# A change to a kernel

A Trainium2 kernel in raw Bass. Each change is traced through the code before it is run; then its result is given, and at the end why.

## The inputs

From the reference program:

~~~python
D_MODEL = 1024
BATCH = 1
SEQ = 256
DEPTH = 2
CHUNK = 64
D_MIX = D_MODEL
D_POOL = D_MIX // 2
POOL_WINDOWS = (2, 4, 8, 16)
N_POOL_GROUPS = len(POOL_WINDOWS)
POOL_GROUP = D_POOL // N_POOL_GROUPS
D_MLSTM = D_MIX - D_POOL
N_MLSTM_HEADS = 4
MLSTM_HEAD_DIM = D_MLSTM // N_MLSTM_HEADS
CONV_WIDTH = 4
D_IN = D_POOL + 4 * D_MLSTM + 2 * N_MLSTM_HEADS
D_FF_DENSE = ((8 * D_MODEL // 3 + 127) // 128) * 128
N_EXPERTS = 8
TOP_K = 2
D_FF_EXPERT = 7 * D_MODEL // 2
N_DENSE_LAYERS = (DEPTH + 1) // 2
N_MOE_LAYERS = DEPTH // 2
ALPHA = (2 * DEPTH) ** 0.25
BETA = (8 * DEPTH) ** -0.25
LN_EPS = 1e-5
kernel_name = "hybrid_pool_mlstm_moe_deepnorm"
_drawn_inputs = setup_inputs
def setup_inputs(seed: int = 0) -> dict:
    key = jax.random.key(seed)
    ks = jax.random.split(key, 24)
    f32 = jnp.float32
    H = N_MLSTM_HEADS
    nrm = lambda k, shape, scale: jax.random.normal(k, shape, f32) * scale
    x = nrm(ks[0], (BATCH, SEQ, D_MODEL), 1.0)
    w_in = nrm(ks[1], (DEPTH, D_MODEL, D_IN), D_MODEL ** -0.5)
    gate_bias0 = jnp.concatenate([jnp.zeros((H,), f32), jnp.linspace(3.0, 6.0, H, dtype=f32)])
    b_gates = gate_bias0[None, :] + nrm(ks[2], (DEPTH, 2 * H), 0.1)
    conv_w = nrm(ks[3], (DEPTH, CONV_WIDTH, 2 * D_MLSTM), CONV_WIDTH ** -0.5)
    conv_b = nrm(ks[4], (DEPTH, 2 * D_MLSTM), 0.02)
    pool_w = nrm(ks[5], (DEPTH, N_POOL_GROUPS, POOL_GROUP, POOL_GROUP), POOL_GROUP ** -0.5)
    pool_scale = 1.0 + nrm(ks[6], (DEPTH, D_POOL), 0.1)
    mlstm_g = 1.0 + nrm(ks[7], (DEPTH, D_MLSTM), 0.1)
    w_out = nrm(ks[8], (DEPTH, D_MIX, D_MODEL), BETA * D_MIX ** -0.5)
    ln1_g = 1.0 + nrm(ks[9], (DEPTH, D_MODEL), 0.05)
    ln1_b = nrm(ks[10], (DEPTH, D_MODEL), 0.02)
    ln2_g = 1.0 + nrm(ks[11], (DEPTH, D_MODEL), 0.05)
    ln2_b = nrm(ks[12], (DEPTH, D_MODEL), 0.02)
    wg_dense = nrm(ks[13], (N_DENSE_LAYERS, D_MODEL, D_FF_DENSE), D_MODEL ** -0.5)
    wu_dense = nrm(ks[14], (N_DENSE_LAYERS, D_MODEL, D_FF_DENSE), D_MODEL ** -0.5)
    wd_dense = nrm(ks[15], (N_DENSE_LAYERS, D_FF_DENSE, D_MODEL), BETA * D_FF_DENSE ** -0.5)
    w_router = nrm(ks[16], (N_MOE_LAYERS, D_MODEL, N_EXPERTS), D_MODEL ** -0.5)
    b_router = nrm(ks[17], (N_MOE_LAYERS, N_EXPERTS), 0.01)
    wg_exp = nrm(ks[18], (N_MOE_LAYERS, N_EXPERTS, D_MODEL, D_FF_EXPERT), D_MODEL ** -0.5)
    wu_exp = nrm(ks[19], (N_MOE_LAYERS, N_EXPERTS, D_MODEL, D_FF_EXPERT), D_MODEL ** -0.5)
    wd_exp = nrm(ks[20], (N_MOE_LAYERS, N_EXPERTS, D_FF_EXPERT, D_MODEL), BETA * D_FF_EXPERT ** -0.5)
    return {"x": x, "w_in": w_in, "b_gates": b_gates, "conv_w": conv_w, "conv_b": conv_b,
            "pool_w": pool_w, "pool_scale": pool_scale, "mlstm_g": mlstm_g, "w_out": w_out,
            "ln1_g": ln1_g, "ln1_b": ln1_b, "ln2_g": ln2_g, "ln2_b": ln2_b,
            "wg_dense": wg_dense, "wu_dense": wu_dense, "wd_dense": wd_dense,
            "w_router": w_router, "b_router": b_router,
            "wg_exp": wg_exp, "wu_exp": wu_exp, "wd_exp": wd_exp}
def setup_inputs(seed=0):
    import zlib
    import numpy as np
    out = dict(_drawn_inputs(seed))
    spreads = {}
    factors = {'conv_b': 8.0, 'b_router': 18.616}
    for name, (base, spread) in spreads.items():
        noise = np.random.default_rng([zlib.crc32(name.encode()), seed]).standard_normal(out[name].shape)
        drawn = base * np.exp(spread * noise) if base else spread * noise
        out[name] = __import__('jax').numpy.asarray(drawn.astype(out[name].dtype))
    for name, factor in factors.items():
        out[name] = (out[name] * factor).astype(out[name].dtype)
    return out
~~~

## The kernel

This version passes the check below. Parts that the changes do not touch are left out, as marked.

~~~python
from contextlib import ExitStack
import numpy as np
import concourse.bass as bass
from concourse import mybir
F32 = mybir.dt.float32
F32R = mybir.dt.float32r
I32 = mybir.dt.int32
ALU = mybir.AluOpType
ACT = mybir.ActivationFunctionType
AX_X = mybir.AxisListType.X
P = 128
T = 256
TT = T // P
D = 1024
DK = D // P
HALF = 512
LAYERS = 2
# ... lines 18 to 26 left out
F_EXP = 3584
# ... lines 28 to 33 left out
EXP_BLOCKS = len(EXP_WIDTH)
# ... lines 35 to 41 left out
MAX_OVER = 4
MAX_ITEMS = E + MAX_OVER
PAIRS = E // 2
UNIT = 2048
RAW = 6
# ... lines 47 to 51 left out
MIXER_UNITS = len(MIXER_KINDS)
# ... lines 53 to 55 left out
ITEM_UNITS = 3 * F_EXP * D // (P * UNIT)
PAIR_UNITS = 2 * ITEM_UNITS
# ... lines 58 to 70 left out
        before = (b - 1) % EXP_BLOCKS
# ... lines 72 to 77 left out
LATE = 2 * block_units(EXP_BLOCKS - 1)
# ... lines 79 to 82 left out
DENSE_UNITS = len(DENSE_ORDER)
MIXER_UNIT0 = [0, MIXER_UNITS + DENSE_UNITS]
DENSE_UNIT0 = MIXER_UNITS
MOE_UNIT0 = 2 * MIXER_UNITS + DENSE_UNITS
# ... lines 87 to 103 left out
        after = {b: v for v, b in down_a.items()}, {b: v for v, b in down_b.items()}
# ... lines 105 to 117 left out
RING = 9
# ... lines 119 to 132 left out
class Steps:
    def __init__(self, eng, sem, base=0):
        self.eng, self.sem, self.base, self.n = eng, sem, base, 0
    def add(self, ins):
        ins.then_inc(self.sem, 1)
        self.n += 1
    def wait(self):
        self.eng.wait_ge(self.sem, self.base + self.n)
    def then(self, ins):
        self.add(ins)
        self.wait()
def build(nc, x, w_in, b_gates, conv_w, conv_b, pool_w, pool_scale, mlstm_g, w_out, ln1_g, ln1_b, ln2_g, ln2_b,
          wg_dense, wu_dense, wd_dense, w_router, b_router, wg_exp, wu_exp, wd_exp, consts, out):
    with ExitStack() as ctx:
        def sb(name, shape, dt=F32):
            return ctx.enter_context(nc.sbuf_tensor(name, shape, dt))
        def sem(name):
            return ctx.enter_context(nc.semaphore(name))
        raw = sb("raw", [P, RAW, UNIT])
        w_hi = sb("w_hi", [P, HIGH, UNIT], F32R)
        w_lo = sb("w_lo", [P, SPLIT, UNIT], F32R)
        tokens = sb("tokens", [P, TT, D])
        work = sb("work", [P, TT, D])
        x_hi = sb("x_hi", [P, DK, T], F32R)
        x_lo = sb("x_lo", [P, DK, T], F32R)
        XG, EH = DK * P, EBLK
        parts = sb("parts", [P, 3 * (XG + EH) + EBLK + TT * P + P + TT * NARROW], F32R)
        cst = sb("cst", [P, C_END])
        par = sb("par", [P, 160])
        gate_w = sb("gate_w", [P, LAYERS, DK, 32 + HEADS])
        gate_raw = sb("gate_raw", [P, LAYERS, DK, 2 * HEADS])
        gate_b = sb("gate_b", [P, LAYERS])
        pool_ws = sb("pool_ws", [P, GROUPS, DH])
        rout_w = sb("rout_w", [P, DK, E])
        rout_b = sb("rout_b", [P, E])
        small = sb("small", [P, 2])
        stats = sb("stats", [P, TT, 2, 6])
        mv = sb("mv", [P, TT, 2])
        rstd = sb("rstd", [P, TT, 2])
        ARENA = 9080
        arena = sb("arena", [P, ARENA])
        at = [0]
        def shaped(v, shape):
            if len(shape) == 1:
                return v
            names = "abcd"[:len(shape)]
            return v.rearrange(f"p ({' '.join(names)}) -> p {' '.join(names)}",
                               **{k: s for k, s in zip(names, shape)})
# ... lines 181 to 190 left out
        decay = shaped(arena[:, 0:HEADS * (T + P)], [HEADS, T + P])
# ... lines 192 to 195 left out
        DVE_CONVS = tuple(c for c in range(8) if c not in POOL_CONVS)
        acc_pool, prod_pool = ubuf[:, 0:2, 16:], ubuf[:, 2, 16:]
        ptmp = carve([2, 16 + T])
        conv_acc = shaped(arena[:, at[0] - 2 * (16 + T):at[0] - 2 * 16], [2, T])
        v_sb = carve([TT, D_MLSTM])
# ... lines 201 to 207 stand in the diff
        r_i, r_f, r_l, r_negm, r_m = (rows[0:HEADS, n, :] for n in range(5))
        y_hi, y_lo = (shaped(parts[:, n * 2048:(n + 1) * 2048], [8, T]) for n in range(2))
        cols = sb("cols", [P, 2, TT, HEADS])
        guard = sb("guard", [P, TT, HEADS])
        rden = sb("rden", [P, TT, HEADS])
        hstats = sb("hstats", [P, TT, HEADS, 6])
        hmv = sb("hmv", [P, TT, HEADS, 2])
        hstd = sb("hstd", [P, TT, HEADS])
        hrstd = sb("hrstd", [P, TT, HEADS])
        dsg = carve([2, T], 2048)
        dh = carve([2, T])
        dh_hi, dh_lo = (shaped(parts[:, n * 2048:(n + 1) * 2048], [2, 4, T]) for n in range(2))
# ... lines 220 to 233 left out
        y_a = carve([D])
        pickc, pickc_n = (shaped(y_a[:, n * TT * P:(n + 1) * TT * P], [TT, P]) for n in range(2))
        scat = carve([2, T])
# ... lines 237 to 239 left out
        y_b = carve([D])
# ... lines 241 to 267 left out
        psum = ctx.enter_context(nc.psum_tensor("bank", [P, 8, HALF], F32))
        bank = [psum[:, n, :] for n in range(8)]
# ... lines 270 to 274 left out
        eps_col = small[:, 1:2]
        landed = [sem(f"landed{n}") for n in range(RAW)]
        fetched = [sem(f"fetched{n}") for n in range(RING)]
        x_in = [sem(f"x_in{t}") for t in range(TT)]
        ident_in, consts_in, par_in, gatew_in, gateb_in, poolw_in, router_in, ln_in, out_done = map(sem, (
            "ident_in", "consts_in", "par_in", "gatew_in", "gateb_in", "poolw_in", "router_in", "ln_in", "out_done"))
        hi_ready, lo_ready = map(sem, ("hi_ready", "lo_ready"))
        unit_done, chunk_done, par_turned, turned, gates_mm, cols_mm, bcast_mm, score_mm, pooly_mm, pv_mm, ht_mm, \
            logit_mm, pos_mm, first_mm, gather_a, gather_b, eturn_a, eturn_b, scat_mm, st_mm, fold_mm, tail_mm = map(sem, (
# ... lines 284 to 286 left out
        xf_act, xhi_ready, gate_i, gate_e, gate_l, zqk_ready, qk_ready, u_ready, sig_ready, decay_ready, \
            guard_ready, hstd_ready, yhi_ready, std_ready, dsilu, dhi_ready, esilu, ehi_a, ehi_b, xg_ready, xgn_ready, \
            expo_ready, ysa_ready, ysb_ready, xthi_ready, scat_ready, foldin_ready = map(sem, (
# ... lines 290 to 294 left out
        par_ready, xf_dve, xlo_ready, absf_ready, rows_ready, conv_ready, v_ready, cols_ready, arg_ready, w_ready, \
            ypool_ready, rden_ready, hvar_ready, h_ready, ym_ready, ylo_ready, var_ready, xhat_ready, dh_ready, \
            dlo_ready, logit_ready, chosen_ready, eh_ready, elo_a, elo_b, xgfirst_ready, xtlo_ready, \
            acc_done, out_ready, steps, count_ready, pick_a, pick_b, pickc_ready, cur_ready, tokens_free, order_ready, table_ready = map(sem, (
                "par_ready", "xf_dve", "xlo_ready", "absf_ready", "rows_ready", "conv_ready", "v_ready",
                "cols_ready", "arg_ready", "w_ready", "ypool_ready", "rden_ready", "hvar_ready", "h_ready",
                "ym_ready", "ylo_ready", "var_ready", "xhat_ready", "dh_ready", "dlo_ready", "logit_ready",
                "chosen_ready", "eh_ready", "elo_a", "elo_b", "xgfirst_ready", "xtlo_ready", "acc_done",
                "out_ready", "steps", "count_ready", "pick_a", "pick_b", "pickc_ready", "cur_ready", "tokens_free",
                "order_ready", "table_ready"))
        small_ready, gatew_zero, gatew_ready, pool_steps, convp_ready, pool_ready, mask_ready, tokens_ready, \
# ... lines 306 to 311 stand in the diff
            if name in R_LN:
                c = R_LN[name] + DK * layer + k
            elif name == "conv_b":
                c = R_CONVB + 8 * layer + k
            elif name == "pool_scale":
                c = R_POOLS + 4 * layer + k
            elif name == "mlstm_g":
# ... lines 319 to 331 left out
        SUM_A, SUM_B = 0, 4
        FIRST_BANKS = ((4, 6), (5, 7))
        FIRST_B_BANKS = (4, 5)
        TAIL_BANKS = (2, 3, 6, 7)
        WORK_A, WORK_B = 2, 6
        def wide_bank(n, width, rows=P):
            return psum[0:rows, n:n + 2, :].rearrange("p a b -> p (a b)")[:, 0:width]
# ... lines 339 to 379 left out
        def sum_event(s, t, n):
            l = (s - 1) // 2
            if (t, n) == (TT - 1, 1):
                return unit_done, DENSE_UNIT0 + DENSE_UNITS if s == 2 else mixer_unit(l, "w", 3) + 1
            return chunk_done, (CHUNKS_MIXER + CHUNKS_DENSE if s == 2 else CHUNKS0[l] + CHUNKS_MIXER) - 3 + 2 * t + n + 1
        def xf_event(s, t, n):
            return (xf_act, xf_dve)[n], 4 * (TT * s + t + 1)
        assert at[0] <= ARENA - UNIT
# ... lines 388 to 394 stand in the diff
            return p * PAIR_UNITS + (MOE_UNIT0 + v - LATE + 1)
        def landing(p, v):
            s = SLOT[v]
            here = uses(s).index(v) + 1 - (1 if s < LATE else 0)
            return fetched[s], p * (16 * len(uses(s))) + 16 * here
        def done_extra(j, u):
            return j * ITEM_UNITS + (MOE_UNIT0 + PAIRS * PAIR_UNITS + u + 1)
        def landing_extra(j, u):
            s = u % RING
            return fetched[s], j * (16 * len(range(s, ITEM_UNITS, RING))) + 16 * (PAIRS * len(uses(s)) + u // RING + 1)
        def high(v):
            return w_hi[:, (MOE_UNIT0 - LATE + v) % HIGH, :]
# ... lines 407 to 412 left out
        def _(sp):
            def load(n, src):
                k, c = src.shape[1], src.shape[2]
                if n >= RAW:
                    sp.wait_ge(lo_ready, n - RAW + 1)
                dst = raw[:, n % RAW, :].rearrange("p (k n) -> p k n", n=c)[:, 0:k, :]
                sp.dma_start(dst, src).then_inc(landed[n % RAW], 16)
            for t in range(TT):
                sp.dma_start(tokens[:, t, :], x_d[:, t, :]).then_inc(x_in[t], 16)
# ... lines 422 to 425 left out
            for n, (kind, half) in enumerate(MIXER_KINDS):
                load(mixer_unit(0, kind, half), mixer_source(0, kind, half))
                if n == SPLIT - 1:
                    sp.dma_start(cst[:, C_TRI:], consts[:, C_TRI:]).then_inc(consts_in, 16)
# ... lines 430 to 436 left out
                    sp.dma_start(par_rows2, conv_w.rearrange("l j (k p) -> (l j k) p", p=P)).then_inc(par_in, 16)
# ... lines 438 to 441 left out
            def fetch(s, src, landed_at):
                n = src.shape[2]
                sp.dma_start(ring[s].rearrange("p (k n) -> p k n", n=n), src).then_inc(landed_at[0], 16)
            def pair_loads(p, order, experts, first=False):
                for v, unit in enumerate(order):
# ... lines 447 to 450 left out
                    if before:
                        sp.wait_ge(lo_ready, done(p, before[-1]))
                    elif not first:
                        sp.wait_ge(lo_ready, done(p - 1, uses(SLOT[v])[-1]))
                    elif v - LATE < RAW:
                        sp.wait_ge(lo_ready, MOE_UNIT0 + v - LATE - RAW + 1)
                    elif SLOT[v] == 1:
                        sp.wait_ge(ylo_ready, 4 * LAYERS)
                    elif SLOT[v] == 2:
                        sp.wait_ge(logit_mm, 1)
                    else:
                        sp.wait_ge(tokens_free, 1)
# ... lines 463 to 465 left out
            def first_expert(stream, kind, b, v):
                if stream == "A":
                    return 0
                if not chosen_b:
                    sp.wait_ge(order_ready, 1)
# ... lines 471 to 482 left out
            for v in range(LATE):
                k, q = divmod(v, LATE // 2)
                if q == 0:
                    e = order_at(slice(E + k, E + k + 1))
                sp.wait_ge(lo_ready, done(PAIRS - 1, uses(SLOT[v])[-1]))
                fetch(SLOT[v], expert_source("d", EXP_BLOCKS - 1, q, e), landing(PAIRS, v))
            sp.wait_ge(table_ready, 1)
            n_over = sp.value_load(order_int[0:1, MAX_ITEMS + 2:MAX_ITEMS + 3], min_val=0, max_val=MAX_OVER)
            with sp.If(0 < n_over):
                with sp.Fori(0, MAX_OVER) as j:
                    with sp.If(j < n_over):
                        e = order_at(bass.ds(j + (E + 2), 1))
# ... lines 495 to 507 stand in the diff
            g.memset(small[:, 0:1], 1.0).then_inc(small_ready, 1)
            g.memset(small[:, 1:2], EPS).then_inc(small_ready, 1)
            g.memset(gate_w[:], 0.0).then_inc(gatew_zero, 1)
            g.memset(shift[:, P // 2:].bitcast(F32), 0.0).then_inc(shift_zero, 1)
            g.memset(fold[0:NARROW, :].bitcast(F32), 0.0).then_inc(fold_zero, 1)
            for l in range(LAYERS):
# ... lines 514 to 516 left out
            pool.wait_ge(gatew_in, 16 * LAYERS)
# ... lines 518 to 522 left out
            def load_ln(s):
                norm, l = NORM[s]
                for n, w in enumerate(((ln1_g, ln1_b), (ln2_g, ln2_b))[norm - 1]):
                    pool.dma_start(ln_rows[s][:, n, :], w[l:l + 1, :].partition_broadcast(P)
                                   .rearrange("p a d -> p (a d)")).then_inc(ln_in, 16)
# ... lines 528 to 533 left out
            def pooling(l):
                st.then(g.memset(ptmp[:, :, 0:16], 0.0))
                for gr in range(GROUPS):
# ... lines 537 to 540 left out
                    if gr:
                        st.wait()
# ... lines 543 to 550 left out
                    g.tensor_tensor(u[:, 16:], src[:, 16:], u[:, 16:], ALU.subtract).then_inc(pool_ready, 1)
                    pool.wait_ge(pool_ready, GROUPS * l + gr + 1)
            def convs(l):
                pool.wait_ge(absf_ready, l + 1)
                for n, c in enumerate(POOL_CONVS):
# ... lines 556 to 560 left out
                    for j in range(1, TAPS):
                        st.then(g.tensor_scalar(prod_pool, zqk[:, c, j:j + T], par_col(("conv_w", j), l, c), None,
                                                ALU.mult))
# ... lines 564 to 566 left out
                        else:
                            ins.then_inc(convp_ready, 1)
                    pool.wait_ge(convp_ready, 2 * l + n + 1)
            def masks(l):
                pool.wait_ge(decay_ready, HEADS * (l + 1))
                for c in (0, T):
# ... lines 573 to 587 stand in the diff
                        .then_inc(tokens_ready, 1)
                if s == 1:
                    pool.wait_ge(tokens_ready, TT * s)
                    load_ln(s + 1)
            pool.wait_ge(consts_in, 16)
            for l in range(LAYERS):
                convs(l)
                masks(l)
                pooling(l)
                token_rows(2 * l + 1)
                if l + 1 < LAYERS:
# ... lines 599 to 605 stand in the diff
            act.dma_start(ident, consts[:, C_ID:C_ID + P]).then_inc(ident_in, 16)
            at_unit = [0]
            def shift_rows():
                act.wait_ge(ident_in, 16)
                a.copy(shift[:, 0:NARROW], ident[:, P - NARROW:]).then_inc(shift_ready, 1)
            def round_unit(s, to, landed_at, free):
                act.wait_ge(*landed_at)
                act.wait_ge(unit_done, free)
                a.copy(to, ring[s]).then_inc(hi_ready, 1)
            def round_expert(p, v):
                if v >= PAIR_UNITS:
                    p, v = p + 1, v - PAIR_UNITS
                round_unit(SLOT[v], high(v), landing(p, v), done(p, v - HIGH))
            def round_hi(n):
# ... lines 620 to 622 left out
                act.wait_ge(landed[n % RAW], 16 * (n // RAW + 1))
                if n >= HIGH:
                    act.wait_ge(unit_done, n - HIGH + 1)
                a.copy(w_hi[:, n % HIGH, :], raw[:, n % RAW, :]).then_inc(hi_ready, 1)
# ... lines 627 to 629 left out
            def norm_std(s, t):
                act.wait_ge(var_ready, TT * (s - 1) + t + 1)
                a.activation(rstd[:, t, 0:1], mv[:, t, 1:2], ACT.Sqrt, bias=eps_col).then_inc(std_ready, 1)
            def turn(s):
                if s:
                    norm_std(s, 0)
                for t in range(TT):
# ... lines 637 to 639 left out
                    for k in range(DK // 2):
                        src = bank[TURN_BANKS[t][0]][:, k * P:(k + 1) * P]
                        if s == 0:
                            a.copy(xf[:, t, k, :], src).then_inc(xf_act, 1)
                        else:
                            norm, l = NORM[s]
                            a.activation(xf[:, t, k, :], src, ACT.Identity, bias=par_col((norm, "b"), l, k),
                                         scale=par_col((norm, "g"), l, k)).then_inc(xf_act, 1)
# ... lines 648 to 658 left out
            def mixer(l):
# ... lines 660 to 663 left out
                a.activation(r_l, r_l, ACT.Exp, scale=-1.0).then_inc(gate_e, 1)
# ... lines 665 to 667 left out
                a.activation(r_l, r_l, ACT.Ln, bias=small[0:HEADS, 0:1]).then_inc(gate_l, 1)
                ahead()
                def copies(kind, c0):
                    for c in range(4):
                        act.wait_ge(*chunk_event(l, kind, c))
                        a.copy(zqk[:, c0 + c, PAD:], bank[c][:, 0:T]).then_inc(zqk_ready, 1)
# ... lines 674 to 703 left out
                a.activation(guard[:].rearrange("p t h -> p (t h)"), cols[:, 1].rearrange("p t h -> p (t h)"),
                             ACT.Exp, scale=-1.0).then_inc(guard_ready, 1)
                ahead()
                act.wait_ge(qk_ready, 8 * (l + 1))
                for c in range(GROUPS):
                    act.wait_ge(*chunk_event(l, "p", c))
                    a.copy(ubuf[:, c, 16:], bank[c][:, 0:T]).then_inc(u_ready, 1)
                ahead()
                ahead()
                def y_round(at_y):
                    a.copy(y_hi[at_y], yT[at_y]).then_inc(yhi_ready, 1)
                act.wait_ge(ypool_ready, 2 * l + 1)
                y_round(Y_PARTS[0])
                for c in range(HEADS):
                    act.wait_ge(*chunk_event(l, "o", c))
                    if l and c == 0:
                        act.wait_ge(tokens_ready, TT * 2)
                    a.activation(sigT[:, c, :], bank[c][:, 0:T], ACT.Sigmoid).then_inc(sig_ready, 1)
                for t in range(TT):
                    act.wait_ge(hvar_ready, TT * l + t + 1)
                    a.activation(hstd[:, t, :], hmv[:, t, :, 1], ACT.Sqrt, bias=eps_col).then_inc(hstd_ready, 1)
# ... lines 725 to 732 left out
            def dense():
# ... lines 734 to 738 left out
                def hidden_hi(c):
                    act.wait_ge(dh_ready, c + 1)
                    if c % 4 == 0 and c >= 8:
                        act.wait_ge(unit_done, dense_unit("d", c // 4 - 2, 1) + 1)
                    a.copy(dh_hi[:, c // 4 % 2, c % 4, :], dh[:, c % 2, :]).then_inc(dhi_ready, 1)
# ... lines 744 to 764 left out
            def token_high(t):
                act.wait_ge(tokens_ready, TT * 2 + t + 1)
                a.copy(xt_hi[:, t, :], tokens[:, t, :]).then_inc(xthi_ready, 1)
# ... lines 768 to 771 left out
            for t in range(TT):
                a.activation(expo[:, t, :], logit[:, t, :], ACT.Exp, bias=top[:, t:t + 1]).then_inc(expo_ready, 1)
            def four(x, n):
                return x[:, 4 * n:4 * n + 4, :].rearrange("p k c -> p (k c)")
            def take_a(i, n):
                act.wait_ge(gather_a, 2 * i + (n - 1))
                a.copy(four(xg_lo, n), bank[GATHER_BANKS[1]])
                a.copy(four(xg_hi, n), bank[GATHER_BANKS[0]]).then_inc(xg_ready, 1)
            def take_b(i, banks):
                for n in range(2):
                    act.wait_ge(gather_b, 2 * i + (n + 1))
                    a.copy(four(xg_n, n), bank[banks[n]]).then_inc(xgn_ready, 1)
            def gate_silu(b, to, n, rows):
                w = EXP_WIDTH[b]
                a.activation(to[0:rows, 0:w], wide_bank(n, w, rows), ACT.Silu).then_inc(esilu, 1)
# ... lines 787 to 801 left out
            def pair(p, first=False, last=False):
                at = IN_FIRST if first else IN_PAIR
                for v in range(LATE if first else 0, PAIR_UNITS):
# ... lines 805 to 807 left out
                    if v in at.gate_a:
                        b = at.gate_a[v]
                        act.wait_ge(unit_done, done(p, v))
# ... lines 811 to 813 left out
                    if v in at.gate_b:
                        b = at.gate_b[v]
                        act.wait_ge(unit_done, done(p, v))
# ... lines 817 to 819 left out
                    if v in at.up_b:
                        b = at.up_b[v]
                        act.wait_ge(unit_done, done(p, v))
# ... lines 823 to 830 left out
                    if v in at.read_a:
                        act.wait_ge(unit_done, done(p, v))
                        hidden_high(p, at.read_a[v])
                    if v in at.read_b:
                        act.wait_ge(unit_done, done(p, v))
# ... lines 836 to 838 left out
                    if v == LATE_A and not first:
                        a.copy(y_a, wide_bank(SUM_A, D)).then_inc(ysa_ready, 1)
                    if v == LATE_B and not first:
                        act.wait_ge(unit_done, done(p, v))
                        a.copy(y_b, wide_bank(SUM_B, D)).then_inc(ysb_ready, 1)
                    if v == STEP_SLOTS:
# ... lines 845 to 847 left out
                        a.copy(scat.rearrange("p a t -> p (a t)"), bank[3]).then_inc(scat_ready, 1)
# ... lines 849 to 852 left out
            def extra(j):
# ... lines 854 to 860 left out
                for u, (_, kind, b, q) in enumerate(EXTRA):
# ... lines 862 to 865 left out
                    act.wait_ge(unit_done, done_extra(j, u))
                    if kind == "g":
                        act.wait_ge(eturn_a, i * FILLS + (turned_fills(b - 1) if b else 0))
                        if b == 0:
                            act.wait_ge(scat_mm, 4 * j + 4 * (PAIRS - 1))
# ... lines 871 to 873 left out
                act.wait_ge(unit_done, done_extra(j, ITEM_UNITS - 1))
                a.copy(y_x, wide_bank(SUM_A, D)).then_inc(ysa_ready, 1)
                act.wait_ge(st_mm, i + 1)
                a.copy(scat_x, bank[3][:, 0:T]).then_inc(scat_ready, 1)
            for n in range(2):
                act.wait_ge(first_mm, n + 1)
                a.copy(four(xg_hi, n), bank[FIRST_BANKS[n][0]]).then_inc(xg_ready, 1)
            pair(0, first=True)
            with act.Fori(1, PAIRS - 1) as p:
                pair(p)
            pair(PAIRS - 1, last=True)
            for v in range(HI_AHEAD, LATE):
                round_expert(PAIRS, v)
# ... lines 887 to 893 stand in the diff
                with act.Fori(0, MAX_OVER) as j:
# ... lines 895 to 901 stand in the diff
            st = Steps(dve, steps)
            at_unit = [0]
            def subtract_unit(s, n, rounded, free):
                dve.wait_ge(hi_ready, rounded)
                dve.wait_ge(unit_done, free)
                v.tensor_tensor(low(n), ring[s], high(n).bitcast(F32), ALU.subtract).then_inc(lo_ready, 1)
            def subtract_expert(p, n):
                if n >= PAIR_UNITS:
                    p, n = p + 1, n - PAIR_UNITS
                subtract_unit(SLOT[n], n, done(p, n), done(p, n - SPLIT))
            def subtract_lo(n):
                if n >= MOE_UNIT0:
# ... lines 914 to 916 left out
                if n >= SPLIT:
                    dve.wait_ge(unit_done, n - SPLIT + 1)
                v.tensor_tensor(w_lo[:, n % SPLIT, :], raw[:, n % RAW, :], w_hi[:, n % HIGH, :].bitcast(F32),
                                ALU.subtract).then_inc(lo_ready, 1)
# ... lines 921 to 923 left out
            def turn(s):
                for t in range(TT):
# ... lines 926 to 928 left out
                    for k in range(DK // 2, DK):
# ... lines 930 to 932 left out
                        else:
                            norm, l = NORM[s]
                            v.tensor_scalar(xf[:, t, k, :], src, par_col((norm, "g"), l, k),
                                            par_col((norm, "b"), l, k), ALU.mult, ALU.add).then_inc(xf_dve, 1)
                if s < 3:
                    for n in range(2):
                        for t in range(TT):
                            dve.wait_ge(xhi_ready, 2 * TT * s + TT * n + t + 1)
                            at_x = (slice(None), slice(4 * n, 4 * n + 4), slice(t * P, (t + 1) * P))
                            v.tensor_tensor(x_lo[at_x], xf[:, t, 4 * n:4 * n + 4, :], x_hi[at_x].bitcast(F32),
                                            ALU.subtract).then_inc(xlo_ready, 1)
            def mixer(l):
                ahead()
                dve.wait_ge(gates_mm, l + 1)
                dve.wait_ge(gateb_in, 16 * 2 * LAYERS)
# ... lines 948 to 963 left out
                st.wait()
# ... lines 965 to 996 left out
                for t in range(TT):
                    dve.wait_ge(*chunk_event(l, "v", t))
                    if l and t == 0:
                        dve.wait_ge(tokens_ready, TT * 2)
# ... lines 1001 to 1046 left out
                def head_stats(t):
# ... lines 1048 to 1052 left out
                    st.wait()
                    for h in range(HEADS):
                        st.add(v.bn_stats(hstats[:, t, h, :], h_norm[t][:, h * DH:(h + 1) * DH]))
                    st.wait()
# ... lines 1057 to 1078 left out
                for t in range(TT):
                    dve.wait_ge(ht_mm, TT * l + t + 1)
                    for h in range(HEADS):
                        v.scalar_tensor_tensor(out=yT[:, GROUPS + h, t * P:(t + 1) * P],
# ... lines 1083 to 1085 left out
                                               op0=ALU.mult, op1=ALU.mult).then_inc(ym_ready, 1)
# ... lines 1087 to 1096 left out
            def normalise(s, t):
                st.wait()
                v.bn_aggr(mv[:, t, :], stats[:, t].rearrange("p a b -> p (a b)")).then_inc(var_ready, 1)
                dve.wait_ge(std_ready, TT * (s - 1) + t + 1)
                dve.wait_ge(var_ready, TT * (s - 1) + t + 1)
                st.then(v.reciprocal(rstd[:, t, 1:2], rstd[:, t, 0:1]))
                v.tensor_scalar(work[:, t, :], work[:, t, :], mv[:, t, 0:1], rstd[:, t, 1:2],
                                ALU.subtract, ALU.mult).then_inc(xhat_ready, 1)
            def dense():
                def mul(c):
# ... lines 1107 to 1109 left out
                    v.tensor_tensor(dh[:, c % 2, :], dsg[:, c % 2, :], bank[(2, 3, 6, 7)[c % 4]][:, T:2 * T],
                                    ALU.mult).then_inc(dh_ready, 1)
                def hidden_lo(c):
                    dve.wait_ge(dhi_ready, c + 1)
                    v.tensor_tensor(dh_lo[:, c // 4 % 2, c % 4, :], dh[:, c % 2, :],
                                    dh_hi[:, c // 4 % 2, c % 4, :].bitcast(F32), ALU.subtract).then_inc(dlo_ready, 1)
# ... lines 1116 to 1143 left out
            def token_low(t):
                dve.wait_ge(xthi_ready, t + 1)
                v.tensor_tensor(xt_lo[:, t, :], tokens[:, t, :], xt_hi[:, t, :].bitcast(F32),
                                ALU.subtract).then_inc(xtlo_ready, 1)
# ... lines 1148 to 1152 left out
            st.wait()
# ... lines 1154 to 1158 left out
            st.wait()
# ... lines 1160 to 1162 left out
            st.wait()
# ... lines 1164 to 1171 left out
            v.tensor_scalar(top, top, -1.0, None, ALU.mult).then_inc(logit_ready, 1)
# ... lines 1173 to 1189 left out
            def narrow_slots(slot_of, combine_of):
                twice = iota[:, 0:NARROW].unsqueeze(1).to_broadcast([P, 2, NARROW])
                for t in range(TT):
                    v.tensor_scalar(pickc_n[:, t, :].rearrange("p (a c) -> p a c", a=2), twice, slot_of(t),
                                    combine_of(t), ALU.is_equal, ALU.mult).then_inc(pickc_ready, 1)
# ... lines 1195 to 1213 left out
            def combine_weights():
# ... lines 1215 to 1220 left out
                st.wait()
            def item_tables(u):
# ... lines 1223 to 1248 left out
                elif u == 18:
                    for j in range(MAX_OVER):
                        st.add(v.tensor_tensor(oprod[:, j], oval, each(osel[:, j, :], 5), ALU.mult))
                    st.wait()
# ... lines 1253 to 1275 left out
            def add_scattered(scattered, n, q, psum):
                t, half = divmod(q, 2)
                dve.wait_ge(scattered, n)
                w = work[:, t, half * HALF:(half + 1) * HALF]
                v.tensor_tensor(w, w, psum[:, :], ALU.add).then_inc(acc_done, 1)
# ... lines 1281 to 1284 left out
            def hidden_low(i, b):
                for half in range(EXP_WIDTH[b] // HALF):
                    dve.wait_ge(ehi_a, i * FILLS + (2 * b + half + 1))
                    v.tensor_tensor(eh_lo[:, 4 * half:4 * half + 4, :].rearrange("p j c -> p (j c)"), bank[WORK_A + half],
                                    eh_hi[:, 4 * half:4 * half + 4, :].rearrange("p j c -> p (j c)").bitcast(F32),
                                    ALU.subtract).then_inc(elo_a, 1)
            def hidden_low_b(i, b):
                n = EXP_WIDTH[b] // P
                dve.wait_ge(ehi_b, i * EXP_BLOCKS + (b + 1))
                v.tensor_tensor(eh_n[:, 0:n, NARROW:],
                                bank[WORK_B][:, 0:n * NARROW].rearrange("p (j c) -> p j c", c=NARROW),
                                eh_n[:, 0:n, 0:NARROW].bitcast(F32), ALU.subtract).then_inc(elo_b, 1)
            def pair(p, first=False, last=False):
                at = IN_FIRST if first else IN_PAIR
                for u in range(LATE if first else 0, PAIR_UNITS):
# ... lines 1300 to 1303 left out
                    if u in at.up_a:
                        b = at.up_a[u]
                        dve.wait_ge(unit_done, done(p, u))
# ... lines 1307 to 1322 left out
            def extra(j):
# ... lines 1324 to 1331 left out
                for u, (_, kind, b, q) in enumerate(EXTRA):
# ... lines 1333 to 1336 left out
                    dve.wait_ge(unit_done, done_extra(j, u))
# ... lines 1338 to 1341 left out
                for q in range(4):
                    add_scattered(scat_mm, 4 * j + (4 * (PAIRS - 1) + q + 1), q, bank[SUM_B + q % 2])
# ... lines 1344 to 1349 left out
                v.tensor_copy(xg_lo[:, 4 * n:4 * n + 4, :].rearrange("p k c -> p (k c)"), bank[FIRST_BANKS[n][1]]) \
                    .then_inc(xgfirst_ready, 1)
            pair(0, first=True)
            with dve.Fori(1, PAIRS - 1) as p:
                pair(p)
# ... lines 1355 to 1378 stand in the diff
            tr = nc.tensor.transpose
            def arrived(n):
                pe.wait_ge(lo_ready, n + 1)
            def product(psum, left, right, first, last):
                mm(psum, left[0], right[0], start=first, stop=False)
                mm(psum, left[0], right[1], start=False, stop=False)
                return mm(psum, left[1], right[0], start=False, stop=last)
            def logits(t, ks):
                for k in ks:
                    pe.wait_ge(*xf_event(3, t, k // 4))
                    last = mm(bank[0][:, t * E:(t + 1) * E], xf[:, t, k, :], rout_w[:, k, :],
                              start=k == 0, stop=k == DK - 1)
                return last
            def turn(s, tiles=range(TT)):
                for t in tiles:
                    if s == 0:
                        pe.wait_ge(x_in[t], 16)
                    else:
                        pe.wait_ge(xhat_ready, TT * (s - 1) + t + 1)
# ... lines 1398 to 1413 left out
            def mixer(l):
                def chunks(kind, half, free=None):
                    arrived(mixer_unit(l, kind, half))
                    hi, lo = parts_of(mixer_unit(l, kind, half), FBLK)
                    for c in range(4):
# ... lines 1419 to 1427 left out
                        if c == 3:
                            last.then_inc(unit_done, 1)
# ... lines 1430 to 1456 left out
                for half in range(2):
# ... lines 1458 to 1460 left out
                    for t in range(TT):
# ... lines 1462 to 1465 left out
                        if t == TT - 1:
                            last.then_inc(unit_done, 1)
# ... lines 1468 to 1518 left out
                def project(units, t):
                    for half in range(2):
                        for q in units:
# ... lines 1522 to 1527 left out
                            if (t, half) == (TT - 1, 1):
                                last.then_inc(unit_done, 1)
# ... lines 1530 to 1550 left out
            def dense():
                def gate_up(b):
                    n = dense_chunks(b)
                    whole = b == DENSE_BLOCKS - 1
                    for kind in "gu":
                        cols_ = slice(0, T) if kind == "g" else slice(T, 2 * T)
                        for half in range(1 if whole else 2):
# ... lines 1558 to 1563 left out
                            for j in range(n):
# ... lines 1565 to 1574 left out
                                if j == n - 1:
                                    last.then_inc(unit_done, 1)
                                elif kind == "u" and (whole or half == 1):
                                    last.then_inc(chunk_done, 1)
                def down(pieces):
# ... lines 1580 to 1582 left out
                    for t in range(TT):
                        for n in range(2):
                            for b, half in pieces:
# ... lines 1586 to 1593 left out
                                if (t, n) == (TT - 1, 1):
                                    last.then_inc(unit_done, 1)
# ... lines 1596 to 1622 left out
            mm(bank[0][:, 4 * E:5 * E], ones, chosen[:, 1, :], start=False, stop=True).then_inc(pos_mm, 1)
# ... lines 1624 to 1642 left out
            def scatter_pair(q, psum, scattered):
                t, n = divmod(q, 2)
                at_t, at_d = slice(t * P, (t + 1) * P), slice(n * HALF, (n + 1) * HALF)
                mm(psum, scat[:, 0, at_t], y_a[:, at_d], start=True, stop=False)
                mm(psum, scat[:, 1, at_t], y_b[:, at_d], start=False, stop=True).then_inc(scattered, 1)
# ... lines 1648 to 1650 left out
            def unit(v, split, stream, kind, b, q):
                times = product if stream == "A" else one_pass
                pe.wait_ge(lo_ready, split)
# ... lines 1654 to 1674 left out
                last.then_inc(unit_done, 1)
# ... lines 1676 to 1692 left out
            def pair(p, first=False, last=False):
                at = IN_FIRST if first else IN_PAIR
                def start_block(stream, kind, b, late):
# ... lines 1696 to 1713 left out
                    elif stream == "A" and not late:
# ... lines 1715 to 1717 left out
                        elif b == 0:
                            pe.wait_ge(acc_done, 4 * p - 2)
                    elif not late:
                        pe.wait_ge(elo_b, EXP_BLOCKS * p + (b + 1))
                        if b == 0 and not first:
                            pe.wait_ge(acc_done, 4 * p)
                    elif stream == "B":
                        pe.wait_ge(elo_b, EXP_BLOCKS * p)
                for u, what in enumerate(PAIR_FIRST if first else PAIR):
# ... lines 1727 to 1746 left out
                    if u in SCATTER and not first:
                        if 0 in SCATTER[u]:
                            pe.wait_ge(scat_ready, p)
                            pe.wait_ge(ysa_ready, p)
                            pe.wait_ge(ysb_ready, p)
# ... lines 1752 to 1767 left out
            def extra(j):
# ... lines 1769 to 1772 left out
                for u, (_, kind, b, q) in enumerate(EXTRA):
# ... lines 1774 to 1777 left out
                    elif q == 0:
# ... lines 1779 to 1781 left out
                        if b == 0:
                            pe.wait_ge(ysa_ready, i)
                    unit(u, done_extra(j, u), "A", kind, b, q)
                pe.wait_ge(pickc_ready, TT * j + (2 * TT * PAIRS + TT))
                for t in range(TT):
                    turned_slots = tr(bank[3][:, t * P:(t + 1) * P], pickc_x[:, t, :], ident)
                turned_slots.then_inc(st_mm, 1)
# ... lines 1789 to 1794 stand in the diff
                        pe.wait_ge(acc_done, 4 * j + (4 * (PAIRS - 1) + q - 1))
                    mm(bank[SUM_B + q % 2], scat_x[:, t * P:(t + 1) * P], y_x[:, n * HALF:(n + 1) * HALF],
                       start=True, stop=True).then_inc(scat_mm, 1)
                pe.wait_ge(acc_done, 4 * j + 4 * PAIRS)
            pe.wait_ge(shift_zero, 1)
            pe.wait_ge(fold_zero, 1)
# ... lines 1801 to 1809 left out
            with pe.Fori(1, PAIRS - 1) as p:
                pair(p)
            pair(PAIRS - 1, last=True)
            pe.wait_ge(elo_a, FILLS * PAIRS)
            for v in range(LATE):
                k, q = divmod(v, LATE // 2)
                if v == LATE // 2:
                    pe.wait_ge(elo_b, EXP_BLOCKS * PAIRS)
# ... lines 1818 to 1831 stand in the diff
    c[:, C_TRI:C_TRI + P] = np.triu(np.ones((P, P)), 1)
    c[:, C_ONES:C_ONES + T] = 1.0
    c[:, C_IOTA:C_IOTA + P] = np.arange(P)
    c[:, C_LT:C_LT + E * E] = np.tril(np.ones((E, E)), -1).reshape(-1)
    for g in range(GROUPS):
        c[:, C_INV + 16 * g:C_INV + 16 * g + 16] = 1.0 / np.minimum(np.arange(16) + 1, 2 << g)
# ... lines 1838 to 1862 left out
~~~

## The check

Each version is built for the chip and then run in the instruction-level simulator with its race detector on. The run must end, and the outputs must be finite and agree with the reference within bounds. A version can fail by a data race, a semaphore race, a deadlock, NaN or inf, wrong values, a read of memory that it has not written, or a refusal by the build. The simulator fills memory that was never written with NaN and refuses most reads of bytes that still belong to an earlier tile.

## Change 1, to the kernel above

~~~diff
--- before.py
+++ after.py
@@ -201,7 +201,9 @@
         par_rows, par_rows2 = v_sb[0:96, 0, 0:P], v_sb[0:64, 1, 0:P]
         sigT = carve([HEADS, T])
         ln_old, ln_new = (shaped(arena[:, n:n + 2 * D], [2, D]) for n in (at[0] - 2 * D, 2048))
-        ln_rows = {1: ln_old, 2: ln_old, 3: ln_new, 4: ln_new}
+        LAST_SLOT = 8
+        ln_last = shaped(raw[:, (MOE_UNIT0 + 4) % RAW, :], [2, D])
+        ln_rows = {1: ln_old, 2: ln_old, 3: ln_new}
         rows = carve([5, T])
         qkT = carve([8, T])
         yT = qkT
@@ -306,6 +308,8 @@
             shift_zero, fold_zero = map(sem, ("small_ready", "gatew_zero", "gatew_ready", "pool_steps", "convp_ready",
                                     "pool_ready", "mask_ready", "tokens_ready", "shift_zero", "fold_zero"))
         shift_ready, turn_go = map(sem, ("shift_ready", "turn_go"))
+        ln_last_in, ysb_half, mean_ready, scale_ready, first_out = map(sem, (
+            "ln_last_in", "ysb_half", "mean_ready", "scale_ready", "first_out"))
         x_d = x.rearrange("b (t p) d -> p (b t) d", p=P)
         out_d = out.rearrange("b (t p) d -> p (b t) d", p=P)
         def par_col(name, layer, k):
@@ -388,7 +392,7 @@
         assert (MOE_UNIT0 - LATE) % SPLIT == 0
         ring = [raw[:, (MOE_UNIT0 + 5) % RAW, :], arena[:, ARENA - UNIT:], arena[:, 0:UNIT],
                 tokens[:].rearrange("p t d -> p (t d)")] + [raw[:, (MOE_UNIT0 + n) % RAW, :] for n in range(5)]
-        assert len(ring) == RING
+        assert len(ring) == RING and LAST_SLOT == RING - 1
         def uses(s):
             return [v for v in range(PAIR_UNITS) if SLOT[v] == s]
         def done(p, v):
@@ -495,13 +499,20 @@
                         for u, (_, kind, b, q) in enumerate(EXTRA):
                             sp.wait_ge(lo_ready, done_extra(j, u - RING if u >= RING else -1))
                             fetch(u % RING, expert_source(kind, b, q, e), landing_extra(j, u))
-            sp.wait_ge(tokens_ready, TT * 3 + 1)
-            sp.dma_start(out_d[:, 0, :], tokens[:, 0, :]).then_inc(out_done, 16)
+            sp.wait_ge(lo_ready, n_over * ITEM_UNITS + (done(PAIRS - 1, PAIR_UNITS + LATE) + max(
+                uses(LAST_SLOT)[-1] - PAIR_UNITS - LATE, RING * (ITEM_UNITS // RING) - 1 - ITEM_UNITS)))
+            for n, w in enumerate((ln2_g, ln2_b)):
+                sp.dma_start(ln_last[:, n, :], w[LAYERS - 1:LAYERS, :].partition_broadcast(P)
+                             .rearrange("p a d -> p (a d)")).then_inc(ln_last_in, 16)
+            for n in range(2):
+                sp.wait_ge(first_out, n + 1)
+                c = slice(n * HALF, (n + 1) * HALF)
+                sp.dma_start(out_d[:, 0, c], tokens[:, 0, c]).then_inc(out_done, 16)
             for n in range(2):
                 c = slice(n * HALF, (n + 1) * HALF)
                 sp.wait_ge(out_ready, n + 1)
                 sp.dma_start(out_d[:, 1, c], tokens[:, 1, c]).then_inc(out_done, 16)
-            sp.wait_ge(out_done, 16 * 3)
+            sp.wait_ge(out_done, 16 * 4)
         @block.gpsimd
         def _(pool):
             g = nc.gpsimd
@@ -573,15 +584,12 @@
                     blk = decay[:, :, c:c + P]
                     g.affine_select(out=blk, in_=blk, compare_op=ALU.is_ge, fill=0.0, base=0,
                                     pattern=[[0, HEADS], [1, P]], channel_multiplier=-1).then_inc(mask_ready, 1)
-            def token_rows(s, tiles=range(TT)):
+            def token_rows(s):
                 if s % 2:
                     pool.wait_ge(ym_ready, TT * HEADS * (s + 1) // 2)
                     load_ln(s)
-                elif s == 4:
-                    pool.wait_ge(tail_mm, 1)
-                    load_ln(s)
                 pool.wait_ge(ln_in, 32 * s)
-                for t in tiles:
+                for t in range(TT):
                     pool.wait_ge(xhat_ready, TT * (s - 1) + t + 1)
                     st.then(g.tensor_tensor(tokens[:, t, :], work[:, t, :], ln_rows[s][:, 0, :], ALU.mult))
                     g.tensor_tensor(tokens[:, t, :], tokens[:, t, :], ln_rows[s][:, 1, :], ALU.add) \
@@ -599,7 +607,18 @@
                     pool.wait_ge(pooly_mm, 2)
                     pool.dma_start(pool_ws[:], pool_w[1].rearrange("g c d -> c g d")).then_inc(poolw_in, 16)
                     token_rows(2 * l + 2)
-            token_rows(4, [0])
+            pool.wait_ge(ln_last_in, 32)
+            pool.wait_ge(mean_ready, 1)
+            for n in range(2):
+                c = slice(n * HALF, (n + 1) * HALF)
+                st.add(g.scalar_tensor_tensor(out=work[:, 0, c], in0=work[:, 0, c], scalar=mv[:, 0, 0:1],
+                                              in1=ln_last[:, 0, c], op0=ALU.subtract, op1=ALU.mult))
+            st.wait()
+            pool.wait_ge(scale_ready, 1)
+            for n in range(2):
+                c = slice(n * HALF, (n + 1) * HALF)
+                g.scalar_tensor_tensor(out=tokens[:, 0, c], in0=work[:, 0, c], scalar=rstd[:, 0, 1:2],
+                                       in1=ln_last[:, 1, c], op0=ALU.mult, op1=ALU.add).then_inc(first_out, 1)
         @block.scalar
         def _(act):
             a = nc.scalar
@@ -887,7 +906,8 @@
             act.wait_ge(unit_done, done(PAIRS, LATE // 2 - 1))
             a.copy(y_a, wide_bank(SUM_A, D)).then_inc(ysa_ready, 1)
             act.wait_ge(unit_done, done(PAIRS, LATE - 1))
-            a.copy(y_b, wide_bank(SUM_B, D)).then_inc(ysb_ready, 1)
+            a.copy(y_b[:, 0:HALF], bank[SUM_B]).then_inc(ysb_ready, 1)
+            a.activation(rstd[:, 0, 0:1], eps_col, ACT.Sqrt, bias=eps_col)
             act.wait_ge(table_ready, 1)
             n_over = act.value_load(order_int[0:1, MAX_ITEMS + 2:MAX_ITEMS + 3], min_val=0, max_val=MAX_OVER)
             with act.If(0 < n_over):
@@ -895,7 +915,8 @@
                     with act.If(j < n_over):
                         extra(j)
             for t in range(TT):
-                norm_std(4, t)
+                act.wait_ge(mean_ready, t + 1)
+                a.activation(rstd[:, t, 0:1], mv[:, t, 1:2], ACT.Sqrt, bias=eps_col).then_inc(std_ready, 1)
         @block.vector
         def _(dve):
             v = nc.vector
@@ -1355,24 +1376,44 @@
             pair(PAIRS - 1, last=True)
             for u in range(AHEAD, LATE):
                 subtract_expert(PAIRS, u)
+            dve.wait_ge(unit_done, done(PAIRS, LATE - 1))
+            v.tensor_copy(y_b[:, HALF:], bank[SUM_B + 1]).then_inc(ysb_half, 1)
             n_over = dve.value_load(order_int[0:1, MAX_ITEMS + 2:MAX_ITEMS + 3], min_val=0, max_val=MAX_OVER)
             with dve.If(0 < n_over):
                 with dve.Fori(0, MAX_OVER) as j:
                     with dve.If(j < n_over):
                         extra(j)
-            for t in range(TT):
-                for n in range(2):
-                    q = 2 * t + n
-                    add_scattered(tail_mm, q + 1, q, bank[TAIL_BANKS[q]])
-                    dve.wait_ge(acc_done, 4 * n_over + (4 * (PAIRS - 1) + q + 1))
-                    st.add(v.bn_stats(stats[:, t, n, :], work[:, t, n * HALF:(n + 1) * HALF]))
-                normalise(4, t)
-            dve.wait_ge(ln_in, 32 * 4)
-            dve.wait_ge(xhat_ready, TT * 4)
+            def last_sums(t, n):
+                q = 2 * t + n
+                add_scattered(tail_mm, q + 1, q, bank[TAIL_BANKS[q]])
+                dve.wait_ge(acc_done, 4 * n_over + (4 * (PAIRS - 1) + q + 1))
+                st.add(v.bn_stats(stats[:, t, n, :], work[:, t, n * HALF:(n + 1) * HALF]))
+            def mean(t):
+                st.wait()
+                v.bn_aggr(mv[:, t, :], stats[:, t].rearrange("p a b -> p (a b)")).then_inc(mean_ready, 1)
+            def scale(t):
+                dve.wait_ge(std_ready, TT * 3 + t + 1)
+                v.reciprocal(rstd[:, t, 1:2], rstd[:, t, 0:1]).then_inc(scale_ready, 1)
+            last_sums(0, 0)
+            last_sums(0, 1)
+            mean(0)
+            last_sums(1, 0)
+            scale(0)
+            last_sums(1, 1)
+            mean(1)
+            dve.wait_ge(ln_last_in, 32)
+            dve.wait_ge(mean_ready, TT)
             for n in range(2):
                 c = slice(n * HALF, (n + 1) * HALF)
-                st.then(v.tensor_tensor(work[:, 1, c], work[:, 1, c], ln_new[:, 0, c], ALU.mult))
-                v.tensor_tensor(tokens[:, 1, c], work[:, 1, c], ln_new[:, 1, c], ALU.add).then_inc(out_ready, 1)
+                st.add(v.scalar_tensor_tensor(out=work[:, 1, c], in0=work[:, 1, c], scalar=mv[:, 1, 0:1],
+                                              in1=ln_last[:, 0, c], op0=ALU.subtract, op1=ALU.mult))
+            scale(1)
+            dve.wait_ge(scale_ready, TT)
+            st.wait()
+            for n in range(2):
+                c = slice(n * HALF, (n + 1) * HALF)
+                v.scalar_tensor_tensor(out=tokens[:, 1, c], in0=work[:, 1, c], scalar=rstd[:, 1, 1:2],
+                                       in1=ln_last[:, 1, c], op0=ALU.mult, op1=ALU.add).then_inc(out_ready, 1)
         @block.tensor
         def _(pe):
             mm = nc.tensor.matmul
@@ -1789,6 +1830,7 @@
                 pe.wait_ge(scat_ready, i + 1)
                 pe.wait_ge(ysa_ready, i + 1)
                 pe.wait_ge(ysb_ready, PAIRS)
+                pe.wait_ge(ysb_half, 1)
                 for q in range(4):
                     t, n = divmod(q, 2)
                     if q >= 2:
@@ -1818,14 +1860,26 @@
                 unit(v, done(PAIRS, v), "AB"[k], "d", EXP_BLOCKS - 1, q)
             pe.wait_ge(table_ready, 1)
             n_over = pe.value_load(order_int[0:1, MAX_ITEMS + 2:MAX_ITEMS + 3], min_val=0, max_val=MAX_OVER)
+            def last_scatter():
+                pe.wait_ge(ysa_ready, PAIRS)
+                for q in range(4):
+                    t, n = divmod(q, 2)
+                    mm(bank[TAIL_BANKS[q]], scat[:, 0, t * P:(t + 1) * P], y_a[:, n * HALF:(n + 1) * HALF],
+                       start=True, stop=False)
+                pe.wait_ge(ysb_ready, PAIRS)
+                for q in range(4):
+                    t, n = divmod(q, 2)
+                    if q == 1:
+                        pe.wait_ge(ysb_half, 1)
+                    mm(bank[TAIL_BANKS[q]], scat[:, 1, t * P:(t + 1) * P], y_b[:, n * HALF:(n + 1) * HALF],
+                       start=False, stop=True).then_inc(tail_mm, 1)
+            with pe.If(n_over < 1):
+                last_scatter()
             with pe.If(0 < n_over):
                 with pe.Fori(0, MAX_OVER) as j:
                     with pe.If(j < n_over):
                         extra(j)
-            pe.wait_ge(ysa_ready, PAIRS)
-            pe.wait_ge(ysb_ready, PAIRS)
-            for q in range(4):
-                scatter_pair(q, bank[TAIL_BANKS[q]], tail_mm)
+                last_scatter()
 def constant_table():
     c = np.zeros((P, C_END), np.float32)
     c[:, C_ID:C_ID + P] = np.eye(P)
~~~

### Trace

1. Hunks in diff order.
 - Views: `ln_last` is `raw[:, (MOE_UNIT0 + 4) % RAW, :]` as [2, D]. `ln_rows[4]` is dropped.
 - Semaphores: five new ones.
 - Assert: `LAST_SLOT == RING - 1`.
 - SP: a `lo_ready` wait, two row loads on `ln_last_in`, tile 0 output in two halves on `first_out`, final count 16 * 4.
 - Pool: `token_rows(4, [0])` becomes four `scalar_tensor_tensor` instructions.
 - ACT: half of `y_b`, an early Sqrt into `rstd[:, 0, 0:1]`, and `mean_ready` waits.
 - DVE: the other half of `y_b` from bank 5, and a reordered last norm.
 - PE: `ysb_half` in `extra`, and `last_scatter` in two branches over banks 2, 3, 6, 7.

2. Size and identity of `ln_last`. One `raw` slot is UNIT = 2048 floats, and [2, D] is 2048, so it fits. `ring` lists `raw[MOE_UNIT0 + 5]`, two arena slots, `tokens`, then `raw[MOE_UNIT0 + 0..4]` at indices 4 to 8. Index 8 is the same bytes as `ln_last`, so LAST_SLOT = 8 is the right name.

3. Does the SP wait cover the last reader of slot 8? `ITEM_UNITS` = 3·3584·1024/(128·2048) = 42 and `PAIR_UNITS` = 84. `done(PAIRS - 1, PAIR_UNITS + LATE)` = MOE_UNIT0 + PAIRS·84 + 1; call the total before extras N, so this is N + 1.
 - With n_over = 0, the last pair use needs `done(PAIRS - 1, uses[-1])` = N + 1 + uses[-1] − 84 − LATE, exactly the first `max` argument.
 - With n_over = 2, extras use slot 8 at u = 8, 17, 26, 35. The last needs `done_extra(1, 35)` = 42 + N + 36 = N + 78. The formula's second argument is 36 − 1 − 42 = −7, giving 84 + N + 1 − 7 = N + 78. It matches.
 - Reachability: uses[-1] is at most 83, so the first argument is at most −1 − LATE; the total never passes N + 42·n_over.

4. Could a late down unit, fetched as pass PAIRS with v < LATE, sit in slot 8? `landing` subtracts one use when `s < LATE`, so the late units occupy slots 0 to LATE − 1. The first-pair branches send `v - LATE < RAW` to raw slots and then name slots 1, 2 and the tokens slot. Starting from v = LATE, six raw slots 4, 5, 6, 7, 8, 0 precede 1, 2, 3, which fits LATE = 4. Slot 8 is not late. The SLOT table itself is left out, but these lines agree.

5. Is ACT also finished with slot 8? `subtract_unit` waits `hi_ready` at the same unit before reading `ring[s]`, so `lo_ready` implies that ACT's copy is done. SP issues every fetch before these loads. The overwrite is ordered.

6. Row loads: both increments go to a dedicated `ln_last_in`, and pool and DVE wait 32. The Trainium skill's DMA page says only the full count means landed; 32 is the full count of both, so no partial read. `w[LAYERS - 1:LAYERS]` of ln2 is the last norm's row.

7. Removed increments. `xhat_ready`, `var_ready`, `ln_in` and `tokens_ready` lose their s = 4 share. Their s = 4 waits (`norm_std(4, t)`, `xhat_ready` TT·4, `ln_in` 32·4, `tokens_ready` TT·3+1) all leave with them. `load_ln` now runs for s = 1, 2, 3, so `ln_in` ends at 96, and `token_rows(3)` waits 96. `std_ready` still reaches 8: `scale(t)` waits 6 + t + 1, matching old `norm_std` numbering.

8. `y_b` split. ACT waits `done(PAIRS, LATE - 1)` and reads bank 4; DVE waits the same value and reads bank 5. PE has finished both banks and, with no extras, next writes 2, 3, 6, 7, so there is no bank collision. The halves written are disjoint. In `extra`, writes to bank SUM_B + q % 2 come after `ysb_ready` PAIRS and `ysb_half` 1. DVE waits only after issuing all `subtract_expert(PAIRS, u)`, which those units need, so no cycle arises.

9. `last_scatter`. Exactly one branch runs: `n_over < 1`, or after the Fori inside `0 < n_over`. `tail_mm` gets four increments either way. Its first four matmuls now need only `ysa_ready` PAIRS. Is a reader of banks 2, 3, 6, 7 still active? Earlier PE waits `elo_a` FILLS·PAIRS and `elo_b` EXP_BLOCKS·PAIRS, and ACT's scat copy precedes its final `y_a` copy. The dropped early `ysb_ready` wait added only ACT's `y_b` copy, which reads none of these banks. Each of the four groups has its own bank, so `start=True` clears no other partial sum. At q = 0 the second half reads `y_b[:, 0:HALF]` after `ysb_ready`; at q = 1 `ysb_half` is awaited; q = 2 and 3 follow.

10. ACT's early Sqrt writes sqrt(2·EPS), finite, into `rstd[:, 0, 0:1]` with no increment. The older DVE reader of that cell is a whole MoE stage earlier and ordered through PE. The real write follows on the same engine; the PSUM page of the Trainium skill calls ScalarE's queue strict FIFO. DVE reads only after `std_ready` 7.

11. DVE order: `mean(0)` puts `mean_ready` at 1; ACT gives `std_ready` 7; `last_sums(1, 0)` intervenes; `scale(0)` waits 7. Then `mean(1)` gives 2, ACT gives 8, and `scale(1)` waits 8. ACT depends on nothing later, so no deadlock. The tile 1 instructions wait `mean_ready` TT for `mv`, `scale_ready` TT for `rstd`, and `st.wait()` for `work`.

12. Pool data. `work[:, 0]` is rewritten after `mean_ready` 1, and `bn_aggr` there follows `st.wait()` on both `bn_stats`, so sums and statistics reads are finished. The second pair of instructions waits `st.wait()` and `scale_ready` 1. `tokens` is ring slot 3, whose last readers are the DVE subtractions that precede `mean(0)`. Values: ((w − mean)·g)·rstd + b is the same norm.

13. Is `scalar_tensor_tensor` legal on GpSimd? All operands are SBUF F32, with [P, 1] scalars. Printed Pool code elsewhere uses only `tensor_tensor`, `tensor_scalar`, `memset` and `affine_select`; `convs` multiplies into `prod_pool` by `tensor_scalar` rather than fusing the tap. That may be a sign of a missing form. The Trainium skill does not say whether GpSimd takes this instruction, so this stays open as a build risk.

14. Output: four DMAs of 16 each give 64, and the wait is 16 * 4. Each follows `first_out` n + 1 or `out_ready` n + 1.

15. Forecast: no ordering or value fault was found. The riskiest new access is the row load over ring slot 8, closed by the `lo_ready` wait of step 3. The remaining doubt is the Pool instruction of step 13, which would show as a refusal by the build. A pass is the more likely result.

Verdict before the run: it passes the check (chance of passing: 68 in 100).

### Result

The version was refused by the build.

~~~text
ValueError: I-2087: Engine Pool is invalid for TensorScalarPtr instruction. Must be DVE. A scalar_tensor_tensor runs only on the Vector engine (DVE), and the compiler refuses the program. Use nc.vector.scalar_tensor_tensor
  line 1914, in kernel: build(nc, *args, out)
  line 516, in build: @block.gpsimd
  line 614, in _: st.add(g.scalar_tensor_tensor(out=work[:, 0, c], in0=work[:, 0, c], scalar=mv[:, 0, 0:1],
~~~

## Trying a fix

Step 13 named this fault as its open build risk. I-2087 rejects Pool for `TensorScalarPtr` at line 614, the first `g.scalar_tensor_tensor`; the later one, into `tokens[:, 0, c]`, would be refused too. Both need `g.tensor_scalar` followed by `g.tensor_tensor`, with a step wait between.

~~~diff
--- before.py
+++ after.py
@@ -612,12 +612,18 @@
             for n in range(2):
                 c = slice(n * HALF, (n + 1) * HALF)
-                st.add(g.scalar_tensor_tensor(out=work[:, 0, c], in0=work[:, 0, c], scalar=mv[:, 0, 0:1],
-                                              in1=ln_last[:, 0, c], op0=ALU.subtract, op1=ALU.mult))
+                st.add(g.tensor_scalar(work[:, 0, c], work[:, 0, c], mv[:, 0, 0:1], None, ALU.subtract))
+            st.wait()
+            for n in range(2):
+                c = slice(n * HALF, (n + 1) * HALF)
+                st.add(g.tensor_tensor(work[:, 0, c], work[:, 0, c], ln_last[:, 0, c], ALU.mult))
             st.wait()
             pool.wait_ge(scale_ready, 1)
             for n in range(2):
                 c = slice(n * HALF, (n + 1) * HALF)
-                g.scalar_tensor_tensor(out=tokens[:, 0, c], in0=work[:, 0, c], scalar=rstd[:, 0, 1:2],
-                                       in1=ln_last[:, 1, c], op0=ALU.mult, op1=ALU.add).then_inc(first_out, 1)
+                st.add(g.tensor_scalar(work[:, 0, c], work[:, 0, c], rstd[:, 0, 1:2], None, ALU.mult))
+            st.wait()
+            for n in range(2):
+                c = slice(n * HALF, (n + 1) * HALF)
+                g.tensor_tensor(tokens[:, 0, c], work[:, 0, c], ln_last[:, 1, c], ALU.add).then_inc(first_out, 1)
         @block.scalar
         def _(act):
~~~

Both forms already stand in Pool code that builds: `tensor_scalar` with a per-partition column in `convs`, and `tensor_tensor` in `token_rows`. Every in-place rewrite of `work[:, 0, c]` is followed by `st.wait()`, and `first_out` still rises twice, so the halves and their DMAs keep their order. The new steps add no SBUF. The remaining risk is a fault in the tail reordering on another engine, which the refusal kept from running; a pass is more likely. Chance of passing: 80 in 100.

The patched version failed with a data race.

~~~text
RaceCondition: Single-core race (core 0)
WRITE(rstd) without proper synchronization with prior op WRITE(rstd) which is Activation instruction #716, but this WRITE is only synchronized with Activation instructions through #715.
Prior Instruction I-3933 : ACT Activation out=[dt.float32@rstd_set:[[4, 128], [1, 1]]] in=[dt.float32@small_set+1:[[2, 128], [1, 1]], dt.float32@small_set+1:[[2, 128], [1, 1]], 1, 0] func=ActivationFunctionType.Sqrt 
Current Instruction I-4269 : ACT Activation wait:S[mean_ready]>=1 out=[dt.float32@rstd_set:[[4, 128], [1, 1]]] in=[dt.float32@mv_set+1:[[4, 128], [1, 1]], dt.float32@small_set+1:[[2, 128], [1, 1]], 1, 0] func=ActivationFunctionType.Sqrt  update:S[std_ready]++1
~~~

### A second try, on top of the first

The build now accepts Pool's instructions, so the first fault is gone; a race that the refusal hid shows. Step 10 took ACT's strict queue order as enough for the overwrite. I-3933, Activation #716, is the early Sqrt of `eps_col` into `rstd[:, 0, 0:1]`, added without an increment. I-4269 is the Sqrt for t = 0 into the same cell. It waits only for `mean_ready` 1, which proves Activation instructions through #715, the one before the early Sqrt. No wait counts #716's completion. The repair has to give the early Sqrt an increment and make ACT wait on it before the final loop. A new semaphore does this without shifting `std_ready`, whose count DVE reads as 7 and 8. The early Sqrt stays where it was.

~~~diff
--- before.py
+++ after.py
@@ -309,6 +309,6 @@
                                     "pool_ready", "mask_ready", "tokens_ready", "shift_zero", "fold_zero"))
         shift_ready, turn_go = map(sem, ("shift_ready", "turn_go"))
-        ln_last_in, ysb_half, mean_ready, scale_ready, first_out = map(sem, (
-            "ln_last_in", "ysb_half", "mean_ready", "scale_ready", "first_out"))
+        ln_last_in, ysb_half, mean_ready, scale_ready, first_out, sqrt_early = map(sem, (
+            "ln_last_in", "ysb_half", "mean_ready", "scale_ready", "first_out", "sqrt_early"))
         x_d = x.rearrange("b (t p) d -> p (b t) d", p=P)
         out_d = out.rearrange("b (t p) d -> p (b t) d", p=P)
@@ -914,5 +914,5 @@
             act.wait_ge(unit_done, done(PAIRS, LATE - 1))
             a.copy(y_b[:, 0:HALF], bank[SUM_B]).then_inc(ysb_ready, 1)
-            a.activation(rstd[:, 0, 0:1], eps_col, ACT.Sqrt, bias=eps_col)
+            a.activation(rstd[:, 0, 0:1], eps_col, ACT.Sqrt, bias=eps_col).then_inc(sqrt_early, 1)
             act.wait_ge(table_ready, 1)
             n_over = act.value_load(order_int[0:1, MAX_ITEMS + 2:MAX_ITEMS + 3], min_val=0, max_val=MAX_OVER)
@@ -921,4 +921,5 @@
                     with act.If(j < n_over):
                         extra(j)
+            act.wait_ge(sqrt_early, 1)
             for t in range(TT):
                 act.wait_ge(mean_ready, t + 1)
~~~

The wait on `sqrt_early` stands between the two writes of `rstd[:, 0, 0:1]` whether or not extras run, so #716 is complete before I-4269 starts. Its only increment comes earlier on ACT and needs nothing after the wait, so no deadlock arises. One semaphore more should fit. The risk left is a further race at the tail, in Pool's or DVE's last instructions; their in-place writes all have step waits, which makes a pass likely. Chance of passing: 83 in 100.

The patched version passed the check.

The check confirms both mends: the build takes Pool's `tensor_scalar` and `tensor_tensor` pairs, and the `sqrt_early` wait ended the race. The patch cures both faults; it was not run on a chip. It gives up the fused Pool instructions for twice as many with two more `st.wait()` calls. The last forecast's "in-place writes all have step waits" is false: `add_scattered` rewrites `work` in place, and DVE then waits on `acc_done`.

## Why change 1 failed

The rule that decides the refusal is the build's own: `scalar_tensor_tensor` runs on the Vector engine alone, whatever its operands and waits. Before the change Pool scaled and shifted tile 0 with `tensor_tensor`, in `token_rows(4, [0])`.

The rule for the race is the race detector's: a second write of the same bytes by one engine other than PE needs the first write's completion behind it, through a wait or an explicit drain. Off PE, queue order alone does not count. Before the change the final Sqrt was the only late write of `rstd[:, 0, 0:1]`; the write for the norm before it was followed by DVE's reciprocal and by later waits between the engines.

On a chip. The build refuses this version, so no program exists and nothing reaches a chip.

The trace in hindsight. Step 13 held the cause of the refusal and left it as "a build risk", while step 15 still ranked a pass first. It listed the SBUF F32 operands and [P, 1] scalars, which do not answer whether the engine has the instruction at all.

The printed code gave a hint. Outside the change, the `scalar_tensor_tensor` shown, in `mixer`, is issued by `v`. Printed Pool arithmetic uses `tensor_tensor` and `tensor_scalar`: `token_rows` spells out multiply then add, and `convs` forms `prod_pool` by a separate multiply.

Step 10 looked at the right pair of writes and closed it too early. It ordered the older DVE reader, but for the second write it rested on ACT's strict FIFO queue, which the race detector does not accept. Step 15's "no ordering or value fault was found" fell with it.

The counts in step 3 (N + 78 for n_over = 2), step 7 (96 for `ln_in`) and step 14 (64) stand on recount. The patched version keeps the orderings of steps 8, 9 and 11 and passed.

To carry over. When a change moves arithmetic to another engine or fuses it there, check first that the engine accepts that exact instruction; `scalar_tensor_tensor` belongs on the Vector engine, not on Pool. When it adds an earlier write to a cell by an engine other than PE, a dummy one included, see that a wait or an explicit drain which covers that write's completion stands before the same engine writes the cell again; an increment on the write itself, waited for, is one way.
